# A change to a kernel

A Trainium2 kernel in raw Bass for eight cores. Each change is traced through the code before it is run; then its result is given, and at the end why.

## The inputs

From the reference program:

~~~python
D_MODEL = 1024
BATCH = 4
SEQ = 4096
DEPTH = 1
HEAD_DIM = 64
MIX_WIDTH = D_MODEL
A_WIDTH = MIX_WIDTH // 2
B_WIDTH = MIX_WIDTH - A_WIDTH
A_HEADS = A_WIDTH // HEAD_DIM
B_Q_HEADS = B_WIDTH // HEAD_DIM
B_KV_HEADS = 2
B_KV_WIDTH = B_KV_HEADS * HEAD_DIM
IN_WIDTH = 3 * A_WIDTH + B_WIDTH + 2 * B_KV_WIDTH
A_CONFIGS = ((128, 1), (512, 4), (2048, 16))
A_BLOCK = 64
B_HALF_WINDOW = 128
B_BLOCK = 128
N_GROUPS = 4
EXPERTS_PER_GROUP = 8
N_EXPERTS = N_GROUPS * EXPERTS_PER_GROUP
TOP_K = 2
D_EXPERT = D_MODEL // 2
PLE_DIM = 256
EPS = 1e-6
NEG = -1e30
kernel_name = "hybrid_dilated_swa_hiermoe_encoder"
def setup_inputs(seed: int = 0) -> dict:
    key = jax.random.key(seed)
    ks = jax.random.split(key, 20)
    f32 = jnp.float32
    def nrm(k, shape, scale):
        return jax.random.normal(k, shape, f32) * scale
    def gain(k, shape):
        return 1.0 + 0.05 * jax.random.normal(k, shape, f32)
    return {
        "x": nrm(ks[0], (BATCH, SEQ, D_MODEL), 1.0),
        "p": nrm(ks[1], (DEPTH, BATCH, SEQ, PLE_DIM), 1.0),
        "g_mix": gain(ks[2], (DEPTH, D_MODEL)),
        "w_in": nrm(ks[3], (DEPTH, D_MODEL, IN_WIDTH), D_MODEL ** -0.5),
        "sink": nrm(ks[4], (DEPTH, B_Q_HEADS), 0.5),
        "g_grp_a": gain(ks[5], (DEPTH, A_WIDTH)),
        "g_grp_b": gain(ks[6], (DEPTH, B_WIDTH)),
        "w_out": nrm(ks[7], (DEPTH, MIX_WIDTH, D_MODEL), MIX_WIDTH ** -0.5),
        "g_ffn": gain(ks[8], (DEPTH, D_MODEL)),
        "w_router_group": nrm(ks[9], (DEPTH, D_MODEL, N_GROUPS), D_MODEL ** -0.5),
        "b_router_group": nrm(ks[10], (DEPTH, N_GROUPS), 0.01),
        "w_router_expert": nrm(ks[11], (DEPTH, D_MODEL, N_EXPERTS), D_MODEL ** -0.5),
        "b_router_expert": nrm(ks[12], (DEPTH, N_EXPERTS), 0.01),
        "w_expert_gate": nrm(ks[13], (DEPTH, N_EXPERTS, D_MODEL, D_EXPERT), D_MODEL ** -0.5),
        "w_expert_up": nrm(ks[14], (DEPTH, N_EXPERTS, D_MODEL, D_EXPERT), D_MODEL ** -0.5),
        "w_expert_down": nrm(ks[15], (DEPTH, N_EXPERTS, D_EXPERT, D_MODEL), D_EXPERT ** -0.5),
        "g_ple": gain(ks[16], (DEPTH, D_MODEL)),
        "w_ple_gate": nrm(ks[17], (DEPTH, D_MODEL, D_MODEL), D_MODEL ** -0.5),
        "w_ple_proj": nrm(ks[18], (DEPTH, PLE_DIM, D_MODEL), PLE_DIM ** -0.5),
        "g_final": gain(ks[19], (D_MODEL,)),
    }
~~~

## The kernel

This version passes the check below. Parts that the changes do not touch are left out, as marked.

~~~python
import os
from contextlib import ExitStack
import numpy as np
import concourse.bass as bass
import concourse.mybir as mybir
from concourse.bass_utils import run_bass_kernel_spmd
F32 = mybir.dt.float32
BF16 = mybir.dt.bfloat16
I32 = mybir.dt.int32
U8 = mybir.dt.uint8
AF = mybir.ActivationFunctionType
ALU = mybir.AluOpType
# ... lines 13 to 16 left out
ARENA = 209920
NEXP = 32
CAP = 192
# ... lines 20 to 22 left out
class Buf:
    __slots__ = ("name", "w", "r")
    def __init__(self, name):
        self.name = name
        self.w = None
        self.r = {}
class Sched:
    ENG = ("pe", "act", "dve", "pool", "sp")
    def __init__(self, nc, stack, tag=""):
# ... lines 32 to 41 left out
        self.last = {}
        for e in ("pe", "act", "dve", "pool"):
            self.sems[e] = stack.enter_context(nc.semaphore("s_" + tag + e))
# ... lines 45 to 76 left out
    def op(self, eng, fn, reads=(), writes=()):
        waits = self._need(eng, self._deps(reads, writes))
        self.cnt[eng] += 1
        tok = (eng, self.cnt[eng])
        self.prog.append((eng, waits, fn, tok, 1))
        for b in reads:
            if b.r.get(eng, 0) < tok[1]:
                b.r[eng] = tok[1]
        for b in writes:
            b.w = tok
            b.r = {}
        return tok
    def dma(self, q, fn, reads=(), writes=(), sem=None):
        if sem is None:
# ... lines 91 to 97 left out
        self.prog.append((q, waits, fn, tok, 16))
# ... lines 99 to 105 left out
    def here(self, eng, fn, reads=()):
        waits = self._need(eng, self._deps(reads, ()))
        self.prog.append((eng, waits, fn, None, 0))
    def barrier(self, skip=()):
        toks = [(k, v) for k, v in self.cnt.items() if v > 0 and k not in skip]
        for e in self.ENG:
            waits = self._need(e, toks)
            if waits:
                self.prog.append((e, waits, None, None, 0))
# ... lines 115 to 129 left out
        while v not in self.rank[k]:
# ... lines 131 to 155 left out
class Arena:
# ... lines 157 to 159 left out
        self.top = 0
    def alloc(self, free, dtype):
        es = 4 if dtype in (F32, I32) else 2
        n = es
        for s in free:
            n *= s
        off = (self.top + 63) // 64 * 64
        assert off + n <= self.n, ("arena overflow", off + n, self.n)
        self.top = off + n
        v = self.t[:, off:off + n].bitcast(dtype)
        if len(free) == 2:
            v = v.rearrange("p (a b) -> p a b", a=free[0])
        elif len(free) == 3:
            v = v.rearrange("p (a b c) -> p a b c", a=free[0], b=free[1])
        return v
def build_nc():
    nc = bass.Bass("TRN2", target_bir_lowering=False)
    def din(name, shape):
        return nc.dram_tensor(name, list(shape), F32, kind="ExternalInput").ap()
# ... lines 179 to 198 left out
    yd = nc.dram_tensor("yd", [CAP * NEXP, 1024], F32).ap()
    xo = nc.dram_tensor("xo", [NTOK * NEXP, 1024], BF16).ap()
    yov = nc.dram_tensor("yov", [NTOK * NEXP, 1024], F32).ap()
    with ExitStack() as stack:
        S = Sched(nc, stack)
        A = Arena(nc, ARENA)
        ps = nc.alloc_psum_tensor("ps", [128, 8, 512], F32)
        b_ps = [Buf("ps%d" % i) for i in range(8)]
        def psb(i):
            return ps[:, i, :]
        def psb16(i):
            return ps[:, i, :].bitcast(BF16)
        ident_f = A.alloc((128,), F32)
        ident_b = A.alloc((128,), BF16)
# ... lines 213 to 230 left out
        before = A.alloc((128,), BF16)
# ... lines 232 to 245 left out
        b_ident, b_gall, b_gT, b_wr, b_rbias, b_esink, b_gfin = [Buf(n) for n in
# ... lines 247 to 257 left out
        S.op("pool", lambda e: e.affine_select(out=before, in_=every, pattern=[[1, 128]],
                                               compare_op=ALU.is_gt, fill=0.0, base=0, channel_multiplier=-1),
# ... lines 260 to 263 left out
        S.op("dve", lambda e: e.memset(thr[:, 0:1], float(CAP)), reads=[b_rc], writes=[b_rc])
        S.op("dve", lambda e: e.memset(mrun, 0.0), writes=[b_mrun])
        S.op("pool", lambda e: e.memset(ident_f, 0.0), writes=[b_ident])
        S.op("pool", lambda e: e.affine_select(out=ident_f, in_=ident_f, pattern=[[-1, 128]],
                                               compare_op=ALU.not_equal, fill=1.0, base=0, channel_multiplier=1),
             reads=[b_ident], writes=[b_ident])
        S.op("dve", lambda e: e.tensor_copy(out=ident_b, in_=ident_f), reads=[b_ident], writes=[b_ident])
        S.op("pool", lambda e: e.memset(gall, 0.0), writes=[b_gall])
        for i, (g, nk) in enumerate(((g_mix, 8), (g_ffn, 8), (g_ple, 8))):
# ... lines 273 to 283 left out
        S.dma("sp", lambda e: e.dma_start(out=rbias[:, 0:4], in_=b_rg.partition_broadcast(128)),
              writes=[b_rbias])
        S.dma("sp", lambda e: e.dma_start(out=rbias[:, 4:36], in_=b_re.partition_broadcast(128)),
              writes=[b_rbias])
        S.dma("sp", lambda e: e.dma_start(out=esink, in_=sink.partition_broadcast(128)),
              writes=[b_esink])
        S.op("act", lambda e: e.activation(out=esink, in_=esink, func=AF.Exp), reads=[b_esink], writes=[b_esink])
        S.op("pe", lambda e: e.transpose(out=psb(0)[:, 0:32], in_=gall[0:32, :], identity=ident_f[0:32, 0:32]),
# ... lines 292 to 297 stand in the diff
            S.op("act", lambda e: e.activation(out=tmp, in_=tmp, func=AF.Sqrt), reads=bufs, writes=bufs)
            S.op("dve", lambda e: e.reciprocal(out=out, in_=tmp), reads=bufs, writes=bufs)
        R1 = A.alloc((65536 // 2,), BF16)
        QT_A = R1[:, 0:8192].rearrange("p (a b) -> p a b", a=4)
        KT_A = R1[:, 8192:8192 + 12288].rearrange("p (a b) -> p a b", a=4)
        VT_A = R1[:, 20480:20480 + 12288].rearrange("p (a b) -> p a b", a=4)
        x1 = R1.bitcast(F32).rearrange("p (t d) -> p t d", t=16)
        r2_off = A.top
        QT_B = A.alloc((4, 2048), BF16)
        KT_B = A.alloc((2, 2176), BF16)
# ... lines 308 to 313 stand in the diff
        junk = A.alloc((1024,), BF16)
        wblk = [A.alloc((8, 768), BF16) for _ in range(2)]
        st1 = A.alloc((24, 4), F32)
        wkb = A.alloc((8, 2, 128), BF16)
        b_wkb = Buf("wkb")
        for g_ in range(2):
            for hh_ in range(2):
# ... lines 321 to 330 left out
        def load_wblk(bi):
            S.dma("pool", lambda e, bi=bi: e.dma_start(
                out=wblk[bi % 2], in_=w_in[:, 768 * bi:768 * (bi + 1)].rearrange("(k p) c -> p k c", p=128)),
                writes=[b_wblk[bi % 2]])
        load_wblk(0)
        load_wblk(1)
        gmb = gT[:, 0:8].unsqueeze(2).to_broadcast([128, 8, 128])
        for t in range(24):
# ... lines 339 to 345 left out
            S.op("dve", lambda e, t=t, s=s: e.tensor_scalar(out=xn[s], in0=xs[s], scalar1=st1[:, t, 2:3],
                                                            scalar2=None, op0=ALU.mult),
                 reads=[b_xs[s], b_st1[t]], writes=[b_xn[s]])
            pb = t % 2
            for k in range(8):
                S.op("pe", lambda e, k=k, s=s, pb=pb: e.transpose(out=psb16(pb)[:, 128 * k:128 * (k + 1)],
                                                                  in_=xn[s][:, 128 * k:128 * (k + 1)],
                                                                  identity=ident_b),
                     reads=[b_xn[s], b_ident], writes=[b_ps[pb]])
            S.op("dve", lambda e, t=t, pb=pb: e.tensor_tensor(
                out=hT[:, :, 128 * t:128 * (t + 1)],
                in0=psb16(pb).rearrange("p (k t) -> p k t", k=8), in1=gmb, op=ALU.mult),
                reads=[b_ps[pb], b_gT], writes=[b_hT[t // 4]])
        evac_rr = [0]
        def evac(out_ap, in_ap, reads, writes):
            evac_rr[0] += 1
            if evac_rr[0] % 2 == 0:
                S.op("act", lambda e: e.copy(out=out_ap, in_=in_ap), reads=reads, writes=writes)
            else:
                S.op("dve", lambda e: e.tensor_copy(out=out_ap, in_=in_ap), reads=reads, writes=writes)
        pbank = [2]
        def proj_fm(wb, lhs_fn, dst, dbuf, tok_blocks):
            for (t0, n) in tok_blocks:
                pb = pbank[0]
                pbank[0] = 2 + (pbank[0] - 2 + 1) % 6
                for k in range(8):
                    S.op("pe", lambda e, k=k, pb=pb, t0=t0, n=n: e.matmul(
                        psb(pb)[:, 0:n], lhsT=lhs_fn(k), rhs=hT[:, k, t0:t0 + n], start=(k == 0), stop=(k == 7)),
                        reads=[wb, b_hT[t0 // 512]], writes=[b_ps[pb]])
                evac(dst[:, t0:t0 + n], psb(pb)[:, 0:n], [b_ps[pb]], [dbuf])
# ... lines 376 to 379 left out
        for j in range(4):
            proj_fm(b_wblk[0], lambda k, j=j: w0[:, k, 128 * j:128 * (j + 1)], QT_A[:, j, :], b_QA, tb_own)
        for j in range(2):
            proj_fm(b_wblk[0], lambda k, j=j: w0[:, k, 512 + 128 * j:512 + 128 * (j + 1)], KT_A[:, j, :], b_KA, tb_all)
        load_wblk(2)
        for j in range(2):
            proj_fm(b_wblk[1], lambda k, j=j: w1[:, k, 128 * j:128 * (j + 1)], KT_A[:, 2 + j, :], b_KA, tb_all)
        for j in range(4):
            proj_fm(b_wblk[1], lambda k, j=j: w1[:, k, 256 + 128 * j:256 + 128 * (j + 1)], VT_A[:, j, :], b_VA, tb_all)
        for j in range(4):
            proj_fm(b_wblk[0], lambda k, j=j: w0[:, k, 128 * j:128 * (j + 1)], QT_B[:, j, :], b_QB, tb_own)
# ... lines 391 to 396 stand in the diff
            S.dma("sp", lambda e, ei=ei: e.dma_start(
                out=xd.rearrange("(p r) d -> p r d", p=128)[:, 4 * ei:4 * ei + 4, :],
                in_=junk4.unsqueeze(1).to_broadcast([128, 4, 1024])),
                reads=[b_junk4, b_fill], sem="d_fill")
        b_fill.w = ("d_fill", S.cnt["d_fill"])
        S.barrier()
        S.emit()
# ... lines 404 to 572 stand in the diff
                    S.op("pe", lambda e, pv=pv, tt=tt, t=t: e.transpose(
                        out=pv[:, tt, :], in_=a[0:65, 128 * t:128 * (t + 1)], identity=ident_f[0:65, 0:65]),
                        reads=[b_acc[acc_i], b_ident], writes=[b_ps[bk]])
                rd = rden[:, acc_i, t0:t0 + n]
                if sink_h is not None:
                    S.op("dve", lambda e, pv=pv, n=n, rd=rd: e.tensor_scalar(
                        out=rd, in0=pv[:, 0:n, 64], scalar1=esink[:, sink_h:sink_h + 1], scalar2=None, op0=ALU.add),
                        reads=[b_ps[bk], b_esink], writes=[b_rden[acc_i]])
                    S.op("dve", lambda e, rd=rd: e.reciprocal(out=rd, in_=rd), reads=[b_rden[acc_i]],
                         writes=[b_rden[acc_i]])
                else:
                    S.op("dve", lambda e, pv=pv, n=n, rd=rd: e.reciprocal(out=rd, in_=pv[:, 0:n, 64]),
                         reads=[b_ps[bk]], writes=[b_rden[acc_i]])
                S.op("dve", lambda e, pv=pv, n=n, rd=rd, t0=t0: e.tensor_tensor(
# ... lines 587 to 755 stand in the diff
            ns = len(stages)
            for i in range(n + ns - 1):
                for s_, f_ in enumerate(stages):
                    t_ = i - s_
                    if 0 <= t_ < n:
                        f_(t_)
        A.top = r2_off
        wout_b = A.alloc((8, 1024), BF16)
        xs3 = [A.alloc((1024,), F32) for _ in range(3)]
        assert A.top <= r3_off
        A.top = after_o
        mixn = [A.alloc((1024,), BF16) for _ in range(3)]
        mixT = [A.alloc((8, 128), BF16) for _ in range(2)]
        h2 = [A.alloc((1024,), F32) for _ in range(2)]
        h2f = [A.alloc((8, 128), F32) for _ in range(2)]
# ... lines 771 to 774 left out
        m_end = A.top
# ... lines 776 to 784 left out
        NSLOT = 4
        W_OFF = [(ARENA - 24576) // 64 * 64]
# ... lines 787 to 798 left out
        def load_expert(ei):
            s_ = ei % NSLOT
# ... lines 801 to 815 left out
        def a3_s0(t):
# ... lines 817 to 824 left out
            for k in range(8):
                S.op("pe", lambda e, k=k: e.transpose(
                    out=psb16(pb)[:, 128 * k:128 * (k + 1)], in_=mixn[s][:, 128 * k:128 * (k + 1)],
                    identity=ident_b), reads=[b_mixn[s], b_ident], writes=[b_ps[pb]])
        def a3_s1(t):
# ... lines 830 to 834 left out
            for hf in range(2):
                ob = 2 + (2 * t + hf) % 3
# ... lines 837 to 841 left out
        def a3_s2(t):
            s = t % 3
            for hf in range(2):
                ob = 2 + (2 * t + hf) % 3
# ... lines 846 to 852 left out
        def m1_s0(t):
# ... lines 854 to 859 left out
            for k in range(8):
                bk = 6 + k // 4
                S.op("pe", lambda e, k=k, bk=bk: e.transpose(
                    out=psb(bk)[:, 128 * (k % 4):128 * (k % 4 + 1)], in_=h2[s][:, 128 * k:128 * (k + 1)],
                    identity=ident_f), reads=[b_h2[s], b_ident], writes=[b_ps[bk]])
        def m1_s1(t):
            s = t % 2
            for hh in range(2):
                bk = 6 + hh
# ... lines 869 to 872 left out
            c0 = 36 * (t % 4)
# ... lines 874 to 978 left out
        def pipeline_back(n, stages):
            ns = len(stages)
# ... lines 981 to 985 left out
        A.top = moe_off
# ... lines 987 to 998 left out
        HC = CAP // 2
        all_xd = [b for bs in b_xd for b in bs]
        moe_al = [b_mixT[0], b_mixT[1], b_h2[0], b_h2[1], b_h2f[0], b_h2f[1], b_gffn, b_rt, b_mb, b_mbx]
        class Stage:
# ... lines 1003 to 1011 left out
            def turn_x(self, i):
                s = i % 2
                for k in range(8):
                    for j in range(2):
                        c0 = (k % 4) * CAP + HC * j
                        self.T.op("pe", lambda e, k=k, j=j, c0=c0: e.transpose(
                            out=psb16(k // 4)[:, c0:c0 + HC], in_=xtok[s][0:HC, j, 128 * k:128 * (k + 1)],
                            identity=ident_b[0:HC, 0:HC]), reads=[self.xt[s]], writes=[self.ps[k // 4]])
                for hh in range(2):
                    src = psb16(hh)[:, 0:4 * CAP].rearrange("p (k t) -> p k t", k=4)
                    dst = hT_e[s][:, 4 * hh:4 * hh + 4, :]
# ... lines 1023 to 1028 left out
            def up(self, i, sl):
                s = i % 2
                for fp in range(2):
                    gb, ub = 2 + 2 * fp, 3 + 2 * fp
                    for (bk, wt, j) in ((gb, wg_b, 0), (ub, wu_b, 1)):
                        for f in (2 * fp, 2 * fp + 1):
                            c0 = CAP * (f % 2)
# ... lines 1036 to 1047 left out
            def down(self, i, sl, dst):
                s = i % 2
                for j in range(2):
                    for hf in range(2):
                        bk = 6 + hf
# ... lines 1053 to 1076 left out
        for ei in range(NEXP):
# ... lines 1078 to 1085 left out
        A.top = W_OFF[1]
# ... lines 1087 to 1089 left out
        A.top = W_OFF[2]
# ... lines 1091 to 1120 left out
        A.top = W_OFF[3]
# ... lines 1122 to 1129 left out
        with nc.If(rounds > 1):
# ... lines 1131 to 1135 left out
            for z in range(0, NZ, 16):
                T.dma("sp", lambda e, z=z: e.dma_start(
                    out=xo.rearrange("(p r) d -> p r d", p=128)[:, z:z + 16, :],
                    in_=zb.unsqueeze(1).to_broadcast([128, 16, 1024])), reads=[q_z], sem="d_qf")
                T.dma("sp", lambda e, z=z: e.dma_start(
                    out=yov.rearrange("(p r) d -> p r d", p=128)[:, z:z + 16, :],
                    in_=oz.unsqueeze(1).to_broadcast([128, 16, 1024])), reads=[q_z], sem="d_qf")
# ... lines 1143 to 1165 left out
            with nc.Fori(0, (rounds - 1) * STEP, STEP) as r0:
                with nc.Fori(0, NEXP) as ex_:
                    ob_ps = [Buf("ps%d" % i) for i in range(8)]
                    ob = [[Buf(n + "0"), Buf(n + "1")] for n in ("xt", "ht", "hd", "sg", "yo", "yd")]
# ... lines 1170 to 1176 left out
                    rows = lambda v: v[bass.ds(ex_, 1), bass.ds(r0, CAP), :].rearrange("o r d -> (o r) d")
# ... lines 1178 to 1229 left out
        def p_s0(t):
# ... lines 1231 to 1235 left out
            for k in range(8):
                S.op("pe", lambda e, k=k: e.transpose(
                    out=psb16(pb)[:, 128 * k:128 * (k + 1)], in_=xn4[s][:, 128 * k:128 * (k + 1)],
                    identity=ident_b), reads=[b_xn4[s], b_ident], writes=[b_ps[pb]])
            tp = 2 + t % 2
            for c in range(2):
                S.op("pe", lambda e, c=c: e.transpose(
                    out=psb16(tp)[:, 128 * c:128 * (c + 1)], in_=pbf[s][:, 128 * c:128 * (c + 1)],
                    identity=ident_b), reads=[b_pbf[s], b_ident], writes=[b_ps[tp]])
# ... lines 1245 to 1344 left out
~~~

## The check

Each version is built for the chip and then run in the instruction-level simulator with its race detector on. The run must end, and the outputs must be finite and agree with the reference within bounds. A version can fail by a data race, a semaphore race, a deadlock, NaN or inf, wrong values, a read of memory that it has not written, or a refusal by the build. The simulator fills memory that was never written with NaN and refuses most reads of bytes that still belong to an earlier tile.

## Change 1, to the kernel above

~~~diff
--- before.py
+++ after.py
@@ -292,6 +292,14 @@
              reads=[b_gall, b_ident], writes=[b_ps[0]])
         S.op("dve", lambda e: e.tensor_copy(out=gT, in_=psb(0)[:, 0:32]), reads=[b_ps[0]], writes=[b_gT])
         base = A.top
+        TAB_OFF = ARENA - 12288
+        keep = A.top
+        A.top = TAB_OFF
+        TA = A.alloc((12, 256), BF16)
+        TB = A.alloc((8, 384), BF16)
+        A.top = keep
+        b_tab = Buf("tab")
+        CFG = ((128, 1), (512, 4), (2048, 16))
         def rstd_ops(ssq, tmp, out, n, bufs):
             S.op("dve", lambda e: e.tensor_scalar(out=tmp, in0=ssq, scalar1=1.0 / n, scalar2=EPS,
                                                   op0=ALU.mult, op1=ALU.add), reads=bufs, writes=bufs)
@@ -308,6 +316,23 @@
         VT_B = A.alloc((2176,), BF16)
         r3_off = A.top
         b_QA, b_KA, b_VA, b_QB, b_KB, b_VB = [Buf(n) for n in ("QA", "KA", "VA", "QB", "KB", "VB")]
+        tmpf = R1.bitcast(F32)
+        for T_, W_, half, exps in ((TA, 256, 64, range(-8, 4)), (TB, 384, 128, range(-1, -9, -1))):
+            ti = tmpf[:, 0:W_].bitcast(I32)
+            ta, tb_, tc = [tmpf[:, 512 * i:512 * i + W_] for i in (1, 2, 3)]
+            S.op("pool", lambda e, ti=ti, W_=W_, half=half: e.iota(ti, pattern=[[-1, W_]], base=half,
+                                                                  channel_multiplier=1), writes=[b_QA])
+            S.op("dve", lambda e, ta=ta, ti=ti: e.tensor_copy(out=ta, in_=ti), reads=[b_QA], writes=[b_QA])
+            S.op("dve", lambda e, ta=ta, tb_=tb_: e.tensor_scalar(out=tb_, in0=ta, scalar1=-1.0, scalar2=None,
+                                                                  op0=ALU.mult), reads=[b_QA], writes=[b_QA])
+            S.op("dve", lambda e, ta=ta, tb_=tb_: e.tensor_max(out=ta, in0=ta, in1=tb_), reads=[b_QA], writes=[b_QA])
+            S.op("dve", lambda e, ta=ta, tc=tc, half=half: e.tensor_scalar(
+                out=tc, in0=ta, scalar1=float(half) + 0.5, scalar2=-131072.0, op0=ALU.is_gt, op1=ALU.mult),
+                reads=[b_QA], writes=[b_QA])
+            for i_, x_ in enumerate(exps):
+                S.op("dve", lambda e, T_=T_, i_=i_, x_=x_, ta=ta, tc=tc: e.scalar_tensor_tensor(
+                    out=T_[:, i_, :], in0=ta, scalar=-8.0 * 2.0 ** x_, in1=tc, op0=ALU.mult, op1=ALU.add),
+                    reads=[b_QA], writes=[b_QA, b_tab])
         hT = A.alloc((8, NLOC), BF16)
         xs = [A.alloc((1024,), F32) for _ in range(2)]
         xn = [A.alloc((1024,), BF16) for _ in range(2)]
@@ -391,6 +416,7 @@
         for g in range(2):
             proj_fm(b_wkb, lambda k, g=g: wkb[:, k, g, :], KT_B[:, g, :], b_KB, tb_b)
         proj_fm(b_wblk[0], lambda k: w0[:, k, 640:768], VT_B, b_VB, tb_b)
+        assert A.top <= TAB_OFF
         b_fill = Buf("fill")
         S.op("dve", lambda e: e.memset(junk4, 0.0), writes=[b_junk4])
         for ei in range(CAP * NEXP // 512):
@@ -404,169 +430,82 @@
         A.top = r3_off
         o_tm = A.alloc((16, 1024), BF16)
         after_o = A.top
-        WA = A.alloc((24, 256), BF16)
-        WB = A.alloc((8, 384), BF16)
         Vc = [A.alloc((32, 2, 65), BF16) for _ in range(2)]
         acc = [A.alloc((2048,), F32) for _ in range(2)]
-        NEB = 4
-        Eb = [A.alloc((512,), F32) for _ in range(NEB)]
-        PT = [A.alloc((512,), BF16) for _ in range(NEB)]
-        trel_i = A.alloc((128,), I32)
-        trel = A.alloc((128,), F32)
-        aabs = A.alloc((128,), F32)
-        amask = A.alloc((128,), F32)
-        etmp = [A.alloc((128,), F32) for _ in range(2)]
+        NPT = 10
+        PT = [A.alloc((2, 512), BF16) for _ in range(NPT)]
         rden = A.alloc((2, 16), F32)
+        assert A.top <= TAB_OFF, A.top
         b_o = [Buf("o%d" % t) for t in range(16)]
-        b_WA, b_WB = Buf("WA"), Buf("WB")
         b_Vc = [Buf("Vc0"), Buf("Vc1")]
         b_acc = [Buf("acc0"), Buf("acc1")]
-        b_E = [Buf("E%d" % i) for i in range(NEB)]
-        b_PT = [Buf("PT%d" % i) for i in range(NEB)]
-        b_trel, b_aabs, b_amask = Buf("trel"), Buf("aabs"), Buf("amask")
-        b_etmp = [Buf("etmp0"), Buf("etmp1")]
+        b_PT = [Buf("PT%d" % i) for i in range(NPT)]
         b_rden = [Buf("rden0"), Buf("rden1")]
-        S.op("pool", lambda e: e.iota(trel_i, pattern=[[1, 128]], base=0, channel_multiplier=-1), writes=[b_trel])
-        S.op("dve", lambda e: e.tensor_copy(out=trel, in_=trel_i), reads=[b_trel], writes=[b_trel])
         S.op("pool", lambda e: e.memset(Vc[0][:, :, :, 64:65], 1.0), writes=[b_Vc[0]])
         S.op("pool", lambda e: e.memset(Vc[1][:, :, :, 64:65], 1.0), writes=[b_Vc[1]])
-        wcount = [0]
-        aab, amk, b_ab = {}, {}, {}
-        for off, half in ((64, 64), (-64, 64), (128, 128), (0, 128), (-128, 128)):
-            aab[off] = A.alloc((128,), F32)
-            amk[off] = A.alloc((128,), F32)
-            b_ab[off] = Buf("ab%d" % off)
-            S.op("dve", lambda e, off=off: e.tensor_scalar(out=etmp[0], in0=trel, scalar1=float(off), scalar2=None,
-                                                           op0=ALU.add),
-                 reads=[b_trel], writes=[b_etmp[0]])
-            S.op("dve", lambda e: e.tensor_scalar(out=etmp[1], in0=etmp[0], scalar1=-1.0, scalar2=None,
-                                                  op0=ALU.mult),
-                 reads=[b_etmp[0]], writes=[b_etmp[1]])
-            S.op("dve", lambda e, off=off: e.tensor_max(out=aab[off], in0=etmp[0], in1=etmp[1]),
-                 reads=[b_etmp[0], b_etmp[1]], writes=[b_ab[off]])
-            S.op("dve", lambda e, off=off, half=half: e.tensor_single_scalar(
-                out=amk[off], in_=aab[off], scalar=float(half) + 0.5, op=ALU.is_le),
-                reads=[b_ab[off]], writes=[b_ab[off]])
-        def gen_entries(off, entries):
-            for (ns, out_ap, wbuf) in entries:
-                i = wcount[0] % 2
-                wcount[0] += 1
-                S.op("act", lambda e, ns=ns, i=i: e.activation(out=etmp[i], in_=aab[off], func=AF.Exp,
-                                                               scale=float(ns)),
-                     reads=[b_ab[off]], writes=[b_etmp[i]])
-                S.op("dve", lambda e, i=i, out_ap=out_ap: e.tensor_tensor(out=out_ap, in0=etmp[i], in1=amk[off],
-                                                                          op=ALU.mult),
-                     reads=[b_etmp[i], b_ab[off]], writes=[wbuf])
-        CFG = ((128, 1), (512, 4), (2048, 16))
-        slopes = [2.0 ** (-(h + 1)) for h in range(8)]
-        b_WAp = [Buf("WAp%d" % i) for i in range(4)]
-        def gen_pair_tables(jp):
-            for part, off in ((0, 64), (1, -64)):
-                ent = []
-                for c, (_, d) in enumerate(CFG):
-                    for h in (2 * jp, 2 * jp + 1):
-                        ent.append((-slopes[h] * d, WA[:, c * 8 + h, 128 * part:128 * (part + 1)], b_WAp[jp]))
-                gen_entries(off, ent)
-        def gen_b_tables():
-            for part, off in ((0, 128), (1, 0), (2, -128)):
-                gen_entries(off, [(-slopes[h], WB[:, h, 128 * part:128 * (part + 1)], b_WB) for h in range(8)])
-        gen_pair_tables(0)
-        rot = {"st": 0, "e": 0, "pt": 0, "ot": 0}
-        pending = []
-        ST_BANKS = (0, 1, 2, 3)
         OT_BANKS = (4, 5)
-        VTR_BANK = 6
-        EP_BANKS = (6, 7, 6)
-        SKEW = 2
-        def submit(front, back):
-            front()
-            if len(pending) >= SKEW:
-                pending.pop(0)()
-            pending.append(back)
-        def flush():
-            while pending:
-                for bk_ in pending.pop(0):
-                    bk_()
-        jobq = {0: [], 1: []}
-        cur_q = [None]
-        def run_job(blocks, actmul, segs, evac_fn, Kb, Qb, Vb, accb):
-            st_ = {}
-            def assign():
-                st_["sb"] = ST_BANKS[rot["st"] % len(ST_BANKS)]
-                rot["st"] += 1
-                st_["ei"] = rot["e"] % NEB
-                rot["e"] += 1
-                st_["pi"] = rot["pt"] % NEB
-                rot["pt"] += 1
-            def qk():
-                sb = st_["sb"]
-                return [(lambda c0=c0, w=w, nk=nk, kt_ap=kt_ap, q_ap=q_ap: S.op(
-                    "pe", lambda e: e.matmul(psb(sb)[0:nk, c0:c0 + w], lhsT=kt_ap, rhs=q_ap, start=True, stop=True),
-                    reads=[Kb, Qb], writes=[b_ps[sb]])) for (c0, w, nk, kt_ap, q_ap) in blocks]
-            def rest():
-                sb, ei, pi = st_["sb"], st_["ei"], st_["pi"]
-                for (rows, vf, w_ap, wbuf) in actmul:
-                    S.op("act", lambda e, rows=rows, vf=vf: e.activation(
-                        out=vf(Eb[ei])[0:rows], in_=vf(psb(sb))[0:rows], func=AF.Exp, scale=0.125),
-                        reads=[b_ps[sb]], writes=[b_E[ei]])
-                for (rows, vf, w_ap, wbuf) in actmul:
-                    S.op("dve", lambda e, rows=rows, vf=vf, w_ap=w_ap: e.tensor_tensor(
-                        out=vf(PT[pi])[0:rows], in0=vf(Eb[ei])[0:rows], in1=w_ap[0:rows], op=ALU.mult),
-                        reads=[b_E[ei], wbuf], writes=[b_PT[pi]])
-            def back():
-                pi = st_["pi"]
+        EP_BANKS = (6, 7)
+        rot = {"st": 0, "pt": 0, "ot": 0, "ep": 0}
+        def next_ep():
+            rot["ep"] += 1
+            return EP_BANKS[rot["ep"] % 2]
+        def unit_front(u):
+            sb = 2 * (rot["st"] % 2)
+            rot["st"] += 1
+            pi = rot["pt"] % NPT
+            rot["pt"] += 1
+            u["pi"] = pi
+            nk, regs, Kb, Qb = u["nk"], u["regs"], u["Kb"], u["Qb"]
+            w = regs[-1][0] + regs[-1][1]
+            uni = len(set((r_[1], r_[4]) for r_ in regs)) == 1
+            for e_ in range(2):
+                tab = u["tab"][e_]
+                if uni:
+                    n, wr_, bo = len(regs), regs[0][1], regs[0][4]
+                    S.op("pe", lambda e, e_=e_, tab=tab: e.matmul(
+                        psb(sb + e_)[0:nk, 0:w].rearrange("p (n w) -> p n w", n=n), lhsT=ident_b[:, 0:nk],
+                        rhs=tab[:, bo:bo + wr_].unsqueeze(1).to_broadcast([128, n, wr_]), start=True, stop=False),
+                        reads=[b_tab, b_ident], writes=[b_ps[sb + e_]])
+                else:
+                    for (c0, wr_, kt, qa, bo) in regs:
+                        S.op("pe", lambda e, e_=e_, tab=tab, c0=c0, wr_=wr_, bo=bo: e.matmul(
+                            psb(sb + e_)[0:nk, c0:c0 + wr_], lhsT=ident_b[:, 0:nk],
+                            rhs=tab[:, bo:bo + wr_], start=(c0 == 0), stop=False),
+                            reads=[b_tab, b_ident], writes=[b_ps[sb + e_]])
+            for (c0, wr_, kt, qa, bo) in regs:
+                for e_ in range(2):
+                    S.op("pe", lambda e, e_=e_, c0=c0, wr_=wr_, kt=kt, qa=qa: e.matmul(
+                        psb(sb + e_)[0:nk, c0:c0 + wr_], lhsT=kt(e_), rhs=qa(e_), start=False,
+                        stop=(c0 == regs[-1][0])),
+                        reads=[Kb, Qb], writes=[b_ps[sb + e_]])
+            S.op("act", lambda e: e.activation(
+                out=PT[pi][0:nk, :, 0:w], in_=ps[0:nk, sb:sb + 2, 0:w], func=AF.Exp, scale=0.125),
+                reads=[b_ps[sb], b_ps[sb + 1]], writes=[b_PT[pi]])
+        def unit_pv(pv):
+            obs = []
+            for e_ in range(2):
                 ob = OT_BANKS[rot["ot"] % 2]
                 rot["ot"] += 1
-                for (ocol, w, parts) in segs:
-                    for n_i, (nk, lhsT_ap, pc0) in enumerate(parts):
-                        S.op("pe", lambda e, ocol=ocol, w=w, nk=nk, lhsT_ap=lhsT_ap, pc0=pc0, n_i=n_i,
-                             last=(n_i == len(parts) - 1): e.matmul(
-                            psb(ob)[0:65, ocol:ocol + w], lhsT=lhsT_ap, rhs=PT[pi][0:nk, pc0:pc0 + w],
-                            start=(n_i == 0), stop=last),
-                            reads=[b_PT[pi], Vb], writes=[b_ps[ob]])
-                out_ap, in_ap, is_add = evac_fn(psb(ob))
-                if is_add:
-                    S.op("dve", lambda e: e.tensor_tensor(out=out_ap, in0=out_ap, in1=in_ap, op=ALU.add),
-                         reads=[b_ps[ob], accb], writes=[accb])
+                obs.append(ob)
+                for i_, (oc, w, u, pc, vt) in enumerate(pv["mm"]):
+                    pi, nk = u["pi"], u["nk"]
+                    first, last = i_ == 0, i_ == len(pv["mm"]) - 1
+                    S.op("pe", lambda e, e_=e_, ob=ob, oc=oc, w=w, pi=pi, nk=nk, pc=pc, vt=vt, first=first,
+                         last=last: e.matmul(
+                        psb(ob)[0:65, oc:oc + w], lhsT=vt(e_, nk), rhs=PT[pi][0:nk, e_, pc:pc + w],
+                        start=first, stop=last),
+                        reads=[b_PT[pi], pv["Vb"]], writes=[b_ps[ob]])
+                dst, src = pv["dst"](acc[e_][0:65]), pv["src"](psb(ob)[0:65])
+                if pv["add"]:
+                    S.op("dve", lambda e, dst=dst, src=src: e.tensor_tensor(out=dst, in0=dst, in1=src, op=ALU.add),
+                         reads=[b_ps[ob], b_acc[e_]], writes=[b_acc[e_]])
                 else:
-                    S.op("dve", lambda e: e.tensor_copy(out=out_ap, in_=in_ap), reads=[b_ps[ob]], writes=[accb])
-            job = (assign, qk, rest, back)
-            if cur_q[0] is None:
-                emit_group([job])
-            else:
-                jobq[cur_q[0]].append(job)
-        def emit_group(jobs):
-            for j in jobs:
-                j[0]()
-            qks = [j[1]() for j in jobs]
-            for i in range(max(len(q) for q in qks)):
-                for q in qks:
-                    if i < len(q):
-                        q[i]()
-            for j in jobs:
-                j[2]()
-            if len(pending) >= 1:
-                for bk_ in pending.pop(0):
-                    bk_()
-            pending.append([j[3] for j in jobs])
-        def emit_pairs():
-            n0, n1 = len(jobq[0]), len(jobq[1])
-            for i in range(max(n0, n1)):
-                grp = []
-                if i < n0:
-                    grp.append(jobq[0][i])
-                if i < n1:
-                    grp.append(jobq[1][i])
-                emit_group(grp)
-            jobq[0], jobq[1] = [], []
-            cur_q[0] = None
-        def flat(v):
-            return v
+                    S.op("dve", lambda e, dst=dst, src=src: e.tensor_copy(out=dst, in_=src),
+                         reads=[b_ps[ob]], writes=[b_acc[e_]])
         def epilogue(acc_i, ch0, sink_h):
             a = acc[acc_i]
-            groups = ((0, 7), (7, 7), (14, 2))
-            for gi, (t0, n) in enumerate(groups):
-                bk = EP_BANKS[gi]
+            for t0, n in ((0, 7), (7, 7), (14, 2)):
+                bk = next_ep()
                 pv = psb(bk)[:, 0:455].rearrange("p (t c) -> p t c", c=65)
                 for tt in range(n):
                     t = t0 + tt
@@ -587,169 +526,156 @@
                     out=o_tm[:, t0:t0 + n, ch0:ch0 + 64], in0=pv[:, 0:n, 0:64],
                     in1=rd.unsqueeze(2).to_broadcast([128, n, 64]), op=ALU.mult),
                     reads=[b_ps[bk], b_rden[acc_i]], writes=[b_o[t] for t in range(t0, t0 + n)])
-        vrot = [0]
-        def build_v(src_fn, tiles, vbuf_i, nheads_cols):
-            vb = Vc[vbuf_i]
-            i = 0
-            while i < len(tiles):
-                grp = tiles[i:i + 8]
-                for s_, (tidx, nk, src) in enumerate(grp):
-                    S.op("pe", lambda e, s_=s_, nk=nk, src=src: e.transpose(
-                        out=psb16(VTR_BANK)[0:nk, 128 * s_:128 * (s_ + 1)], in_=src, identity=ident_b),
-                        reads=[src_fn, b_ident], writes=[b_ps[VTR_BANK]])
-                t0 = grp[0][0]
-                n = len(grp)
-                S.op("act", lambda e, t0=t0, n=n: e.copy(
-                    out=vb[:, t0:t0 + n, :, 0:64],
-                    in_=psb16(VTR_BANK)[:, 0:128 * n].rearrange("p (t h c) -> p t h c", t=n, h=2)),
-                    reads=[b_ps[VTR_BANK]], writes=[b_Vc[vbuf_i]])
-                i += 8
+        def v_batch(src_buf, grp, vi):
+            bk = next_ep()
+            for s_, (tidx, nk, src) in enumerate(grp):
+                S.op("pe", lambda e, s_=s_, nk=nk, src=src: e.transpose(
+                    out=psb16(bk)[0:nk, 128 * s_:128 * (s_ + 1)], in_=src, identity=ident_b),
+                    reads=[src_buf, b_ident], writes=[b_ps[bk]])
+            t0, n = grp[0][0], len(grp)
+            nk = grp[0][1]
+            S.op("dve", lambda e: e.tensor_copy(
+                out=Vc[vi][0:nk, t0:t0 + n, :, 0:64],
+                in_=psb16(bk)[0:nk, 0:128 * n].rearrange("p (t h c) -> p t h c", t=n, h=2)),
+                reads=[b_ps[bk]], writes=[b_Vc[vi]])
         def dil(ap2, d):
             return ap2.rearrange("p (u d) -> p d u", d=d)
-        def e3(n, w):
-            return lambda tl: tl[:, 0:n * w].rearrange("p (n w) -> p n w", n=n)
-        vsel = [0]
+        groups = []
         for jj in range(4):
-            if jj + 1 < 4:
-                gen_pair_tables(jj + 1)
-            if jj == 2:
-                gen_b_tables()
-            b_WA = b_WAp[jj]
             for c, (_, d) in enumerate(CFG):
                 N = NTOK // d // 128
-                nt = N + 1
-                vi = vsel[0] % 2
-                vsel[0] += 1
+                vi = len(groups) % 2
                 vsrc = dil(VT_A[:, jj, :], d)
-                tiles = []
-                for r in range(d):
-                    for j in range(nt):
-                        nk = 64 if (d == 16 and j == 1) else 128
-                        tiles.append((r * nt + j, nk, vsrc[:, r, 128 * j:128 * j + nk]))
-                build_v(b_VA, tiles, vi, 2)
-                vb = Vc[vi]
-                for e_ in range(2):
-                    cur_q[0] = e_
-                    h = 2 * jj + e_
-                    pr = slice(64 * e_, 64 * e_ + 64)
-                    qd = dil(QT_A[pr, jj, :], d)
-                    kd = dil(KT_A[pr, jj, :], d)
-                    accv = dil(acc[e_][0:65, :], d)
-                    hc = c * 8 + h
-                    Wfull = WA[:, hc, :]
-                    is_add = (c > 0)
-                    nkL = 64 if d == 16 else 128
-                    def ktile(r, j, nk=128):
-                        return kd[:, r, 128 * j:128 * j + nk]
-                    def vt(r, j, nk=128):
-                        return vb[0:nk, r * nt + j, e_, :]
-                    for r0 in range(0, d, 8):
-                        n = min(8, d - r0)
-                        blocks, segs = [], []
-                        for rr in range(n):
-                            r = r0 + rr
-                            blocks.append((64 * rr, 64, 128, ktile(r, 0), qd[:, r, 0:64]))
-                            segs.append((64 * rr, 64, [(128, vt(r, 0), 64 * rr)]))
-                        am = [(128, e3(n, 64), Wfull[:, 192:256].unsqueeze(1).to_broadcast([128, n, 64]), b_WA)]
-                        run_job(blocks, am, segs,
-                                lambda ot, r0=r0, n=n, accv=accv, is_add=is_add: (
-                                    accv[:, r0:r0 + n, 0:64], e3(n, 64)(ot)[0:65], is_add),
-                                b_KA, b_QA, b_Vc[vi], b_acc[e_])
-                    full = list(range(1, N))
+                if d == 16:
+                    vid = lambda r, j: 16 * j + r
+                    tiles = [(vid(r, j), 64 if j else 128, vsrc[:, r, 128 * j:128 * j + (64 if j else 128)])
+                             for j in range(2) for r in range(16)]
+                else:
+                    vid = lambda r, j, N=N: r * (N + 1) + j
+                    tiles = [(vid(r, j), 128, vsrc[:, r, 128 * j:128 * j + 128])
+                             for r in range(d) for j in range(N + 1)]
+                vb_ = [(b_VA, tiles[i:i + 8], vi) for i in range(0, len(tiles), 8)]
+                qd, kd = dil(QT_A[:, jj, :], d), dil(KT_A[:, jj, :], d)
+                tabs = [TA[:, 2 * c + 7 - (2 * jj + e_), :] for e_ in range(2)]
+                def reg(c0, w, r, j, q0, bo, nk=128, qd=qd, kd=kd):
+                    return (c0, w, lambda e_: kd[64 * e_:64 * e_ + 64, r, 128 * j:128 * j + nk],
+                            lambda e_: qd[64 * e_:64 * e_ + 64, r, q0:q0 + w], bo)
+                def vt(r, j, vid=vid, vi=vi):
+                    return lambda e_, nk: Vc[vi][0:nk, vid(r, j), e_, :]
+                def unit(regs, nk=128, tabs=tabs):
+                    return {"regs": regs, "nk": nk, "tab": tabs, "Kb": b_KA, "Qb": b_QA, "pv": []}
+                def pvs(mm, dst, src, c=c, vi=vi):
+                    return {"mm": mm, "dst": dst, "src": src, "add": c > 0, "Vb": b_Vc[vi]}
+                units = []
+                if d == 16:
+                    for hb in range(2):
+                        ub = unit([reg(64 * i, 64, 8 * hb + i, 1, 64, 0, 64) for i in range(8)], 64)
+                        units.append(ub)
+                        for q4 in range(2):
+                            r0 = 8 * hb + 4 * q4
+                            ua = unit([reg(128 * i, 128, r0 + i, 0, 0, 64) for i in range(4)])
+                            units.append(ua)
+                            mm = []
+                            for i in range(4):
+                                mm.append((128 * i, 128, ua, 128 * i, vt(r0 + i, 0)))
+                                mm.append((128 * i + 64, 64, ub, 64 * (4 * q4 + i), vt(r0 + i, 1)))
+                            ua["pv"].append(pvs(
+                                mm, lambda a, r0=r0: dil(a, 16)[:, r0:r0 + 4, :],
+                                lambda o: o.rearrange("p (n w) -> p n w", n=4)))
+                else:
                     for r in range(d):
-                        ii = 0
-                        while ii + 1 < len(full):
-                            i0 = full[ii]
-                            blocks, segs = [], []
-                            for sgi in range(2):
-                                i_ = i0 + sgi
-                                q_ap = qd[:, r, 128 * i_ - 64:128 * i_ + 64]
-                                blocks.append((256 * sgi, 128, 128, ktile(r, i_ - 1), q_ap))
-                                blocks.append((256 * sgi + 128, 128, 128, ktile(r, i_), q_ap))
-                                segs.append((128 * sgi, 128, [(128, vt(r, i_ - 1), 256 * sgi),
-                                                              (128, vt(r, i_), 256 * sgi + 128)]))
-                            am = [(128, e3(2, 256), Wfull.unsqueeze(1).to_broadcast([128, 2, 256]), b_WA)]
-                            run_job(blocks, am, segs,
-                                    lambda ot, r=r, i0=i0, accv=accv, is_add=is_add: (
-                                        accv[:, r:r + 1, 128 * i0 - 64:128 * i0 + 192], e3(1, 256)(ot)[0:65],
-                                        is_add),
-                                    b_KA, b_QA, b_Vc[vi], b_acc[e_])
-                            ii += 2
-                    if len(full) % 2 == 1:
-                        i_ = full[-1]
-                        for r0 in range(0, d, 2):
-                            n = min(2, d - r0)
-                            blocks, segs = [], []
-                            for rr in range(n):
-                                r = r0 + rr
-                                q_ap = qd[:, r, 128 * i_ - 64:128 * i_ + 64]
-                                blocks.append((256 * rr, 128, 128, ktile(r, i_ - 1), q_ap))
-                                blocks.append((256 * rr + 128, 128, 128, ktile(r, i_), q_ap))
-                                segs.append((128 * rr, 128, [(128, vt(r, i_ - 1), 256 * rr),
-                                                             (128, vt(r, i_), 256 * rr + 128)]))
-                            am = [(128, e3(n, 256), Wfull.unsqueeze(1).to_broadcast([128, n, 256]), b_WA)]
-                            run_job(blocks, am, segs,
-                                    lambda ot, r0=r0, n=n, i_=i_, accv=accv, is_add=is_add: (
-                                        accv[:, r0:r0 + n, 128 * i_ - 64:128 * i_ + 64], e3(n, 128)(ot)[0:65],
-                                        is_add),
-                                    b_KA, b_QA, b_Vc[vi], b_acc[e_])
-                    for r0 in range(0, d, 4):
-                        n = min(4, d - r0)
-                        blocks, segs = [], []
-                        for rr in range(n):
-                            r = r0 + rr
-                            q_ap = qd[:, r, 128 * N - 64:128 * N]
-                            blocks.append((128 * rr, 64, 128, ktile(r, N - 1), q_ap))
-                            blocks.append((128 * rr + 64, 64, nkL, ktile(r, N, nkL), q_ap))
-                            segs.append((64 * rr, 64, [(128, vt(r, N - 1), 128 * rr),
-                                                        (nkL, vt(r, N, nkL), 128 * rr + 64)]))
-                        def vprev(tl, n=n):
-                            return tl[:, 0:128 * n].rearrange("p (n a w) -> p n a w", n=n, a=2)[:, :, 0, :]
-                        def vcur(tl, n=n):
-                            return tl[:, 0:128 * n].rearrange("p (n a w) -> p n a w", n=n, a=2)[:, :, 1, :]
-                        am = [(128, vprev, Wfull[:, 0:64].unsqueeze(1).to_broadcast([128, n, 64]), b_WA),
-                              (nkL, vcur, Wfull[:, 128:192].unsqueeze(1).to_broadcast([128, n, 64]), b_WA)]
-                        run_job(blocks, am, segs,
-                                lambda ot, r0=r0, n=n, N=N, accv=accv, is_add=is_add: (
-                                    accv[:, r0:r0 + n, 128 * N - 64:128 * N], e3(n, 64)(ot)[0:65], is_add),
-                                b_KA, b_QA, b_Vc[vi], b_acc[e_])
-                emit_pairs()
-            flush()
-            for e_ in range(2):
-                epilogue(e_, 64 * (2 * jj + e_), None)
-            if jj == 3:
-                for t in range(16):
+                        ue = unit([reg(0, 192, r, 0, 0, 64), reg(192, 192, r, N - 1, 128 * N - 192, 0),
+                                   reg(384, 64, r, N, 128 * N - 64, 0)])
+                        units.append(ue)
+                        loc = {0: (ue, 0, 0), N - 1: (ue, 192, 128 * N - 192), N: (ue, 384, 128 * N - 64)}
+                        for j in range(1, N - 1, 2):
+                            um = unit([reg(0, 256, r, j, 128 * j - 64, 0), reg(256, 256, r, j + 1, 128 * j + 64, 0)])
+                            units.append(um)
+                            loc[j], loc[j + 1] = (um, 0, 128 * j - 64), (um, 256, 128 * j + 64)
+                            for b in range(N // 4):
+                                if j + 1 == min(4 * b + 4, N - 2):
+                                    mm = []
+                                    for par in (0, 1):
+                                        for jt in range(4 * b - 1, 4 * b + 5):
+                                            if jt % 2 != par or jt < 0:
+                                                continue
+                                            lo = max(512 * b, 128 * jt - 64, 0)
+                                            hi = min(512 * b + 512, 128 * jt + 192)
+                                            uu, uc, uq = loc[jt]
+                                            mm.append((lo - 512 * b, hi - lo, uu, uc + lo - uq, vt(r, jt)))
+                                    um["pv"].append(pvs(
+                                        mm, lambda a, r=r, b=b, d=d: dil(a, d)[:, r, 512 * b:512 * b + 512],
+                                        lambda o: o))
+                groups.append({"units": units, "v": vb_, "ep": [(e_, 64 * (2 * jj + e_), None) for e_ in range(2)]
+                               if c == 2 else []})
+        vi = len(groups) % 2
+        tiles = [(j, 128, VT_B[:, 128 * j:128 * (j + 1)]) for j in range(17)]
+        for hp in range(4):
+            g = hp // 2
+            def breg(c0, w, j, q0, bo, hp=hp, g=g):
+                return (c0, w, lambda e_: KT_B[64 * e_:64 * e_ + 64, g, 128 * j:128 * j + 128],
+                        lambda e_: QT_B[64 * e_:64 * e_ + 64, hp, q0:q0 + w], bo)
+            def vt(j, vi=vi, g=g):
+                return lambda e_, nk: Vc[vi][0:nk, j, g, :]
+            units, loc = [], {}
+            for j in range(16):
+                if j == 0:
+                    regs = [breg(0, 256, 0, 0, 128)]
+                elif j == 15:
+                    regs = [breg(0, 256, 15, 1792, 0), breg(256, 128, 16, 1920, 0)]
+                else:
+                    regs = [breg(0, 384, j, 128 * (j - 1), 0)]
+                u = {"regs": regs, "nk": 128, "tab": [TB[:, 2 * hp + e_, :] for e_ in range(2)],
+                     "Kb": b_KB, "Qb": b_QB, "pv": []}
+                units.append(u)
+                loc[j] = (u, 0, max(0, 128 * (j - 1)))
+                if j == 15:
+                    loc[16] = (u, 256, 1920)
+                for b in range(4):
+                    if j == min(4 * b + 4, 15):
+                        mm = []
+                        for jt in (4 * b + 1, 4 * b + 4, 4 * b - 1, 4 * b, 4 * b + 2, 4 * b + 3):
+                            if jt < 0:
+                                continue
+                            lo = max(512 * b, 128 * (jt - 1))
+                            hi = min(512 * b + 512, 128 * (jt + 2))
+                            uu, uc, uq = loc[jt]
+                            mm.append((lo - 512 * b, hi - lo, uu, uc + lo - uq, vt(jt)))
+                        u["pv"].append({"mm": mm, "dst": lambda a, b=b: a[:, 512 * b:512 * b + 512],
+                                        "src": lambda o: o, "add": False, "Vb": b_Vc[vi]})
+            groups.append({"units": units,
+                           "v": [(b_VB, tiles[i:i + 8], vi) for i in range(0, 17, 8)] if hp == 0 else [],
+                           "ep": [(e_, 512 + 64 * (2 * hp + e_), 2 * hp + e_) for e_ in range(2)]})
+        for args in groups[0]["v"]:
+            v_batch(*args)
+        lag, eps, sq = [], [], []
+        for gi, gr in enumerate(groups):
+            nv = list(groups[gi + 1]["v"]) if gi + 1 < len(groups) else []
+            for ui, u in enumerate(gr["units"]):
+                unit_front(u)
+                lag.append(u)
+                if len(lag) > 2:
+                    for pv in lag.pop(0)["pv"]:
+                        unit_pv(pv)
+                if ui >= 1 and eps:
+                    epilogue(*eps.pop(0))
+                    if not eps and gi == 12:
+                        sq = list(range(16))
+                elif ui >= 2 and nv:
+                    v_batch(*nv.pop(0))
+                elif sq:
+                    t = sq.pop(0)
                     S.op("act", lambda e, t=t: e.activation(
                         out=junk3, in_=o_tm[:, t, 0:512], func=AF.Square, accum_out=st3[:, 0, t:t + 1]),
                         reads=[b_o[t]], writes=[b_junk3, b_st3])
-        vi = vsel[0] % 2
-        vsel[0] += 1
-        tiles = [(j, 128, VT_B[:, 128 * j:128 * (j + 1)]) for j in range(17)]
-        build_v(b_VB, tiles, vi, 2)
-        vb = Vc[vi]
-        for h in range(8):
-            jj, e_, g = h // 2, h % 2, h // 4
-            cur_q[0] = e_
-            pr = slice(64 * e_, 64 * e_ + 64)
-            ai = h % 2
-            for i_ in range(16):
-                jlo, jhi = max(0, i_ - 1), min(16, i_ + 1)
-                nb = jhi - jlo + 1
-                q_ap = QT_B[pr, jj, 128 * i_:128 * (i_ + 1)]
-                blocks, parts = [], []
-                for bi, j in enumerate(range(jlo, jhi + 1)):
-                    blocks.append((128 * bi, 128, 128, KT_B[pr, g, 128 * j:128 * (j + 1)], q_ap))
-                    parts.append((128, vb[:, j, g, :], 128 * bi))
-                wo = 128 * (jlo - i_ + 1)
-                am = [(128, (lambda tl, nb=nb: tl[:, 0:128 * nb]), WB[:, h, wo:wo + 128 * nb], b_WB)]
-                run_job(blocks, am, [(0, 128, parts)],
-                        lambda ot, i_=i_, ai=ai: (acc[ai][0:65, 128 * i_:128 * (i_ + 1)], ot[0:65, 0:128], False),
-                        b_KB, b_QB, b_Vc[vi], b_acc[ai])
-            if e_ == 1:
-                emit_pairs()
-                flush()
-                epilogue(0, 512 + 64 * (h - 1), h - 1)
-                epilogue(1, 512 + 64 * h, h)
+            assert not nv and not eps
+            eps = list(gr["ep"])
+        while lag:
+            for pv in lag.pop(0)["pv"]:
+                unit_pv(pv)
+        for a_ in eps:
+            epilogue(*a_)
+        assert not sq
         S.barrier()
         S.emit()
         def pipeline(n, stages):
~~~

### Trace

**1. Hunks in order.**
- Hunk at 292: places `TA` (12x256 bf16) and `TB` (8x384 bf16) at `TAB_OFF = ARENA - 12288`, restores `A.top`, and adds `b_tab` and `CFG`.
- Hunk at 308: builds both tables, with scratch in `R1` under `b_QA`.
- Hunk at 391: adds `assert A.top <= TAB_OFF`.
- Hunk at 404: removes `WA`, `WB`, `Eb`, `etmp` and the job queues. Adds ten `PT` slots of (2, 512), score banks 0-3 in pairs, PV banks 4/5 and shared banks 6/7.
- Hunk at 587: adds `v_batch` (now on DVE), the list of 16 `groups`, a lag of two units, and interleaved epilogues and squares.

**2. Table space.** `TAB_OFF` = 209920-12288 = 197632 = 64x3088. TA takes 12x256x2 = 6144 and TB 8x384x2 = 6144, so the end is exactly 209920. The attention phase is base + 94976 (R1 65536, QT_B 16384, KT_B 8704, VT_B 4352) + o_tm 32768 + Vc 16640 + acc 16384 + PT 20480 + rden 128 = base + 181376, so base may reach 16256. Phase one is base + 94976 + hT 49152 + xs 8192 + xn 4096 + junk 2048 + wblk 24576 + st1 384 + wkb 4096 = base + 187520, so base may reach 10112 less hidden allocations. The allocations of lines 213-230 and 232-245 are left out, so this assert stays an open build risk.

**3. Are the table values right?** The iota gives half + p - col. Scratch ends at float 1536+384 = 1920, byte 7680, inside QT_A's 16384 bytes. `b_QA` orders it against the later projections and against the second iota. For TA, x = -8+index and index = 2c+7-h, so x = 2c-1-h. The old slope was 2^-(h+1) times d = 4^c, which is equal. Indices run from 0 (c=0, h=7) to 11 (c=2, h=0). TB index h gives 2^-(h+1). Distances reach 191 and 255; an integer below 256 times a power of two is exact in bf16. The factor 8 cancels `scale=0.125`. Masked entries become about -16384 and exp gives 0. The mask is `> half+0.5`, the complement of the old `is_le`.

**4. Is the geometry right?** Key tile j in A serves queries 128j-64+col, distance p+64-col. For j=0 `bo` is 64 from q=0. For j=N-1 the region is 128N-192, w 192, and for j=N it is 128N-64, w 64. For d=16, `ua` covers q 0..127 with bo 64 and `ub` covers q 64..127 with bo 0, nk 64. In B, q = 128(j-1)+col and half 128 fit; j=0 has bo 128, j=15 starts at 1792, j=16 at 1920. All agree.

**5. Score accumulation.** Could a second `start` erase a partial sum? Non-uniform `ue` issues bias at c0 = 0, 192, 384 with `start=(c0 == 0)`, so one clear comes first and the rest overwrite on clear bits. The uniform case is one matmul over n*wr columns. QK then has `start=False` and adds to exactly those columns. The head pair's row tiles write separate banks, sb and sb+1. The K=128 bias precedes in order on the same queue, and the PSUM page's collision concerns different row tiles of one mode.

**6. PV accumulation.** d=1, b=0: even tiles write 0-192 (j=0), 192-448 (2), 448-512 (4); odd tiles then add 64-320 and 320-512. b=3: jt 12 covers 1536-1728, 14 covers 1728-1984, 16 covers 1984-2048; odd 11, 13, 15 add. For d=4, loc[3] = (ue,192,320) and loc[4] = (ue,384,448). B with b=0: jt 1 writes 0-384, jt 4 writes 384-512, then 0, 2, 3 add. b=3: jt 13 gives 1536-1920, 16 gives 1920-2048, then 11, 12, 14, 15. For d=16, ub adds to 64..127 of each set region. Each bank starts once, and every later piece is wholly on set or wholly on clear bits.

**7. Does a PT slot get reused too soon?** d=1 has `ue` as unit 0 and `um` as units 1-7. The b=3 PV hangs on unit 7 and reads unit 0. It is issued after the front of unit 9, whose slot is 9 away; unit 10 would take slot 0 and comes next. The fit is exact with NPT = 10. In B the PV on unit 8 reads from unit 3 and is issued after unit 10, eight slots. WAR on reuse goes through `b_PT`.

**8. Accumulators against late epilogues.** After a c=2 group, ui=1 pops the last old PV and then emits epilogue 0; ui=2 pops the new unit 0, then emits epilogue 1. New unit 0 is `ue` or B's j=0, and neither has a PV. The first new write to `acc` comes at ui=4 or later, so the old sums are not overwritten.

**9. Vc double buffer.** `v_batch` runs at ui >= 2, after the previous group's last PV at ui=1. Units against batches: d=1 has 8 units, minus two epilogues leaves 5 slots for 3 batches. d=4 has 6 slots for 4. d=16 has 6 units, 4 slots for 3. So `assert not nv and not eps` holds. For d=16, tiles are ordered by j, so each batch has one nk and consecutive `vid`; 64-row tiles are read only at [0:64]. B uses slot 12%2 = 0 while group 11 has slot 1. Squares start in gi 12 at ui=3, take 13 there and 3 in gi 13, after all A channels are written.

**10. Late-bound closures.** The uniform bias lambda uses `wr_` and `bo`, which the next loop rebinds. The `uni` test requires all (w, bo) equal, so the values do not change. `pi`, `sb`, `w`, `nk` stay fixed per call; other lambdas bind by defaults, `qd`, `kd`, `vid`, `tabs` among them.

**11. Operand legality.** ACT reads `ps[0:nk, sb:sb+2, 0:w]`, two banks in one instruction; the Trainium skill's advanced page allows this on TRN2, and both bank buffers are in `reads`. DVE adds have one PSUM input, and partitions start at 0. The moving broadcast is a step-0 pattern along the free dimension. `b_tab` is written in setup. The expert weights overlay the end of the arena; the printed barrier follows the last table read, and `load_expert` is defined after it. Its hidden calls cannot be checked.

**12. Weighing.** No fault was followed to a failure. The riskiest new access is the read of unit 0's `PT` in the b=3 PV, closed by `NPT = 10` with `len(lag) > 2`. What remains is phase-one space, whose total is not visible. The forecast is that the version passes.

Verdict before the run: it passes the check (chance of passing: 83 in 100).

### Result

The version passed the check. It also gave the right result on a Trainium2 chip.

## Why change 1 passed

A near version failed with a data race:

~~~text
PsumBankConflict: PSUM bank conflict (core 0): PE WRITE(ps) and the earlier PE WRITE(ps) both use PSUM bank 1, partitions 0-31, and nothing orders them: the earlier instruction is PE instruction #1226 and engine PE is only synchronized with PE instructions through #1208. PSUM collision: two Tensor Engine matmuls from different row tiles (stationary operands at SBUF partitions 0 and 64, tiling mode 64x64) write the same PSUM bank quadrant (partitions 0-63 and 0-63) without ordering. The PE array runs different row tiles of one tiling mode concurrently; on trn2 this is NRT error 1004 (PSUM_COLLISION) at 4 or more fp32 columns per matmul and silently wrong sums at 1-2 columns.
[cut]
~~~

From that version to this one:

~~~diff
--- before.py
+++ after.py
@@ -464,12 +464,12 @@
                     n, wr_, bo = len(regs), regs[0][1], regs[0][4]
                     S.op("pe", lambda e, e_=e_, tab=tab: e.matmul(
-                        psb(sb + e_)[0:nk, 0:w].rearrange("p (n w) -> p n w", n=n), lhsT=ident_b[0:nk, 0:nk],
-                        rhs=tab[0:nk, bo:bo + wr_].unsqueeze(1).to_broadcast([nk, n, wr_]), start=True, stop=False),
+                        psb(sb + e_)[0:nk, 0:w].rearrange("p (n w) -> p n w", n=n), lhsT=ident_b[:, 0:nk],
+                        rhs=tab[:, bo:bo + wr_].unsqueeze(1).to_broadcast([128, n, wr_]), start=True, stop=False),
                         reads=[b_tab, b_ident], writes=[b_ps[sb + e_]])
                 else:
                     for (c0, wr_, kt, qa, bo) in regs:
                         S.op("pe", lambda e, e_=e_, tab=tab, c0=c0, wr_=wr_, bo=bo: e.matmul(
-                            psb(sb + e_)[0:nk, c0:c0 + wr_], lhsT=ident_b[0:nk, 0:nk],
-                            rhs=tab[0:nk, bo:bo + wr_], start=(c0 == 0), stop=False),
+                            psb(sb + e_)[0:nk, c0:c0 + wr_], lhsT=ident_b[:, 0:nk],
+                            rhs=tab[:, bo:bo + wr_], start=(c0 == 0), stop=False),
                             reads=[b_tab, b_ident], writes=[b_ps[sb + e_]])
             for (c0, wr_, kt, qa, bo) in regs:
~~~

The place most likely to break is the d=16 unit `ub`, with `nk` = 64. Its QK for `e_` = 1 takes operands from partitions 64-127 and writes `psb(sb + 1)[0:64]`. The bias for that bank is written just before, by another matmul.

In the near version the bias used `lhsT=ident_b[0:nk, 0:nk]`, a 64-row operand at partition 0. Bias and QK were then row tiles 0 and 64 of mode 64x64 in one bank. The message reports exactly those tiles and that mode, in bank 1. Groups 0 and 1 hold 16 units, so the first `ub` gets `sb` = 0 and its `e_` = 1 bank is 1. The pair is likely this bias and this QK; the message does not name the source lines.

Here `lhsT=ident_b[:, 0:nk]` and the `[128, n, wr_]` moving operand span all 128 rows, so the bias is not a 64-row tile beside the QK. The zero identity rows 64-127 add nothing for finite table entries. The two heads' QKs, which are different row tiles, write `sb` and `sb + 1`.

The rule comes from the message and the PSUM page: different row tiles of one tiling mode may not write one bank quadrant unordered. Queue order alone does not prevent it.

The trace in hindsight. The forecast was right. Step 5 decided it: it separated the head pair's banks and named "The K=128 bias" against "different row tiles of one mode". It did not walk `ub`, where the margin is smallest: a bias cut to 64 rows there brings the near version's fault.

The sums in step 2 (181376, 187520), the PV spans in step 6, the ten-slot distance in step 7 and the batch counts in step 9 all recount.

The result settles the doubt in step 2 about hidden allocations: both `TAB_OFF` asserts held. Step 11's doubt about hidden `load_expert` calls produced no fault in the run. Those two steps rested on left-out lines.

To carry over. When a bias matmul is put in front of a 64-row matmul in the same PSUM bank, compare the stationary operands' start partitions and row counts at the smallest shape. Two different row tiles of one mode may not write one bank quadrant without an ordering beyond the queue.
